# A change to a kernel

A Trainium2 kernel in raw Bass. Each change is traced through the code before it is run; then its result is given, and at the end why.

## The inputs

From the reference program:

~~~python
D_MODEL = 1024
BATCH = 1
SEQ = 256
DEPTH = 2
A_WIDTH = D_MODEL // 2
A_HEAD_DIM = 128
A_HEADS = A_WIDTH // A_HEAD_DIM
A_CHUNK = 64
B_WIDTH = D_MODEL - A_WIDTH
B_HEAD_DIM = 64
B_HEADS = B_WIDTH // B_HEAD_DIM
B_CONFIGS = ((128, 1), (512, 4), (2048, 16))
EVEN_IN = 5 * A_WIDTH + 3 * B_WIDTH
C_HEADS = 8
C_HEAD_DIM = D_MODEL // C_HEADS // 2
C_Q_BLOCK = 128
ODD_IN = 3 * D_MODEL
D_FF = 2816
N_EXPERTS = 8
TOP_K = 2
ROPE_THETA = 10000.0
LN_EPS = 1e-5
RMS_EPS = 1e-5
MASK_VALUE = -1e30
MIN_FORGET = 1e-30
DEEPNORM_ALPHA = (2 * DEPTH) ** 0.25
DEEPNORM_BETA = (8 * DEPTH) ** -0.25
N_EVEN = (DEPTH + 1) // 2
N_ODD = DEPTH // 2
F32 = jnp.float32
kernel_name = 'hybrid_hgrn2_dilated_diffattn_moe_encoder'
_drawn_inputs = setup_inputs
def setup_inputs(seed: int = 0) -> dict:
    key = jax.random.key(seed)
    keys = iter(jax.random.split(key, 32))
    D = D_MODEL
    beta = DEEPNORM_BETA
    def normal(shape, scale):
        return jax.random.normal(next(keys), shape, F32) * scale
    def gain(shape):
        return 1.0 + normal(shape, 0.02)
    even_cols = jnp.concatenate([jnp.ones((3 * A_WIDTH,), F32), jnp.full((A_WIDTH,), beta, F32),
                                 jnp.ones((A_WIDTH + 2 * B_WIDTH,), F32), jnp.full((B_WIDTH,), beta, F32)])
    odd_cols = jnp.concatenate([jnp.ones((2 * D,), F32), jnp.full((D,), beta, F32)])
    return {
        'x': normal((BATCH, SEQ, D), 1.0),
        'ev_w_in': normal((N_EVEN, D, EVEN_IN), D ** -0.5) * even_cols,
        'ev_lb_logits': normal((N_EVEN, A_WIDTH), 0.5),
        'ev_hgrn_norm': gain((N_EVEN, A_HEAD_DIM)),
        'ev_w_out': normal((N_EVEN, D, D), beta * D ** -0.5),
        'ev_ln1_g': gain((N_EVEN, D)),
        'ev_ln1_b': normal((N_EVEN, D), 0.02),
        'ev_w1': normal((N_EVEN, D, D_FF), beta * D ** -0.5),
        'ev_w3': normal((N_EVEN, D, D_FF), beta * D ** -0.5),
        'ev_w2': normal((N_EVEN, D_FF, D), beta * D_FF ** -0.5),
        'ev_ln2_g': gain((N_EVEN, D)),
        'ev_ln2_b': normal((N_EVEN, D), 0.02),
        'od_w_in': normal((N_ODD, D, ODD_IN), D ** -0.5) * odd_cols,
        'od_lambda': normal((N_ODD, 4, C_HEAD_DIM), 0.1),
        'od_subln': gain((N_ODD, 2 * C_HEAD_DIM)),
        'od_w_out': normal((N_ODD, D, D), beta * D ** -0.5),
        'od_ln1_g': gain((N_ODD, D)),
        'od_ln1_b': normal((N_ODD, D), 0.02),
        'od_router': normal((N_ODD, D, N_EXPERTS), D ** -0.5),
        'od_w1': normal((N_ODD, N_EXPERTS, D, D_FF), beta * D ** -0.5),
        'od_w3': normal((N_ODD, N_EXPERTS, D, D_FF), beta * D ** -0.5),
        'od_w2': normal((N_ODD, N_EXPERTS, D_FF, D), beta * D_FF ** -0.5),
        'od_ln2_g': gain((N_ODD, D)),
        'od_ln2_b': normal((N_ODD, D), 0.02),
    }
def setup_inputs(seed=0):
    import zlib
    import numpy as np
    out = dict(_drawn_inputs(seed))
    spreads = {}
    factors = {'ev_hgrn_norm': 8.0,
     'ev_ln2_g': 2.701,
     'od_lambda': 8.0,
     'od_subln': 37.427,
     'od_ln1_g': 7.564,
     'od_ln1_b': 16.445,
     'od_ln2_g': 22.649,
     'od_ln2_b': 23.264,
     'ev_ln2_b': 2.831}
    for name, (base, spread) in spreads.items():
        noise = np.random.default_rng([zlib.crc32(name.encode()), seed]).standard_normal(out[name].shape)
        drawn = base * np.exp(spread * noise) if base else spread * noise
        out[name] = __import__('jax').numpy.asarray(drawn.astype(out[name].dtype))
    for name, factor in factors.items():
        out[name] = (out[name] * factor).astype(out[name].dtype)
    return out
~~~

## The kernel

This version passes the check below. Parts that the changes do not touch are left out, as marked.

~~~python
import math
from contextlib import ExitStack
import numpy as np
import concourse.bass as bass
from concourse import mybir
ALU = mybir.AluOpType
ACT = mybir.ActivationFunctionType
AX_X = mybir.AxisListType.X
F32 = mybir.dt.float32
F32R = mybir.dt.float32r
U8 = mybir.dt.uint8
I32 = mybir.dt.int32
P = 128
S, D = 256, 1024
NT = S // P
KD = D // P
# ... lines 17 to 21 left out
NE = 8
# ... lines 23 to 32 left out
NB = 512
UB = 6
TILE = 3 * NB
NH = FF - (UB - 1) * NB
GT = 4
RAW = 2 * GT
G_SQ = [(2, NB)] * GT
THIRDS = ((0, 3), (3, 3), (6, 2))
UP_END = (6, 12, 18, 24, 30, 33)
# ... lines 42 to 66 left out
def constants():
# ... lines 68 to 80 left out
    before = np.broadcast_to((e[None, :] < e[:, None]).astype(np.float32).reshape(1, -1), (P, NE * NE))
# ... lines 82 to 88 left out
def trunk(nc, a, c, out):
    with ExitStack() as ctx:
        sem = lambda name: ctx.enter_context(nc.semaphore(name))
# ... lines 92 to 106 left out
        whi = [own(f"whi{i}", [P, TILE], F32R) for i in range(GT)]
        wlo = [own(f"wlo{i}", [P, TILE], F32R) for i in range(GT)]
        x = own("x", [P, NT, D])
        xT_at = cur[0]
        xT_hi = own("xT_hi", [P, KD, S], F32R)
        xT_lo = own("xT_lo", [P, KD, S], F32R)
        small = own("small", [P, 3, P])
        ident, earlier, slots = small[:, 0, :], small[:, 1, :], small[:, 2, :]
        rope = own("rope", [P, NT, 2, BD // 2])
        stat = own("stat", [P, NT, 2, 6])
        mv = own("mv", [P, NT, 2])
        ln_rs = own("ln_rs", [P, NT])
        neg_half = own("neg_half", [P, 8])
        router = own("router", [P, KD, NE])
        before = own("before", [P, NE, NE])
# ... lines 122 to 174 left out
        xn, m2 = at("xn", [P, NT, D], F32, after_gains)
# ... lines 176 to 181 left out
        pick, m9 = at("pick", [P, NT, P], F32, m8)
# ... lines 183 to 185 left out
        xT_f, m14 = at("xT_f", [P, KD, S], F32, m5)
        route, m16 = at("route", [P, 12, NT, NE], F32, m13)
        cmp, m17 = at("cmp", [P, 2, NT, NE, NE], F32, m16)
        ones, m19 = at("ones", [P, P], F32, m17)
        seat, m20 = at("seat", [P, NT, 2 * NE], F32, m19)
# ... lines 191 to 202 left out
        psum = ctx.enter_context(nc.psum_tensor("psum", [P, 8, 512], F32))
        raw_full = [sem(f"raw_full{i}") for i in range(RAW)]
        late_full = sem("late_full")
        hi_done, lo_done, tile_used = sem("hi_done"), sem("lo_done"), sem("tile_used")
        const_in, small_in, band_in, lb_in = sem("const_in"), sem("small_in"), sem("band_in"), sem("lb_in")
        x_in = [sem(f"x_in{t}") for t in range(NT)]
        lev_in, vec_in, gain_in, rope_in = (sem(n) for n in ("lev_in", "vec_in", "gain_in", "rope_in"))
        dve_link, pool_link = sem("dve_link"), sem("pool_link")
        t_ps, t_hi, t_lo = sem("t_ps"), sem("t_hi"), sem("t_lo")
        in_act, in_dve = sem("in_act"), sem("in_dve")
        ln_mv, ln_rstd = sem("ln_mv"), sem("ln_rstd")
        ln_done0, ln_done1, mix_done = sem("ln_done0"), sem("ln_done1"), sem("mix_done")
        up_silu, up_h = sem("up_silu"), sem("up_h")
        ht_ps, ht_hi, ht_lo = sem("ht_ps"), sem("ht_hi"), sem("ht_lo")
        g_sig, g_k, g_f, g_ln, g_hi, g_lo, g_lev = (sem(n) for n in ("g_sig", "g_k", "g_f", "g_ln", "g_hi", "g_lo", "g_lev"))
        gate_c = sem("gate_c")
        lb_e, lb_d = sem("lb_e"), sem("lb_d")
        rope_done = sem("rope_done")
        bt_ps, bt_act, bt_dve, bq_ps, bq_move = (sem(n) for n in ("bt_ps", "bt_act", "bt_dve", "bq_ps", "bq_move"))
        b_s, b_nm, b_p, b_n, b_tp, b_te, b_av = (sem(n) for n in ("b_s", "b_nm", "b_p", "b_n", "b_tp", "b_te", "b_av"))
        ht2_ps, ht2_act, ht2_dve = sem("ht2_ps"), sem("ht2_act"), sem("ht2_dve")
        e_ps, e_exp, e_qk, s_ps, s_copy, s_mask, o_ps = (sem(n) for n in ("e_ps", "e_exp", "e_qk", "s_ps", "s_copy", "s_mask", "o_ps"))
        r_sq, r_ms, r_rs = (sem(n) for n in ("r_sq", "r_ms", "r_rs"))
        rope2_pool = sem("rope2_pool")
# ... lines 227 to 234 stand in the diff
        rows_in, y_sent, back_in0, back_in1, back_used = (sem(n) for n in ("rows_in", "y_sent", "back_in0", "back_in1", "back_used"))
        m_silu, m_h, m_tp, m_thi, m_tlo, m_yhi, m_ylo, m_sc, m_acc = (
            sem(n) for n in ("m_silu", "m_h", "m_tp", "m_thi", "m_tlo", "m_yhi", "m_ylo", "m_sc", "m_acc"))
        on_kept, heads_out = sem("on_kept"), sem("heads_out")
        ones_set, sub_in, lm_in, lam_s, vec_zero = (sem(n) for n in ("ones_set", "sub_in", "lm_in", "lam_s", "vec_zero"))
        rows_done, out_sent = sem("rows_done"), sem("out_sent")
        def turned_at(i):
            return 4 * i if i < 2 else 4 * i - 2
# ... lines 243 to 255 left out
        def by_bank(xT, b):
            return xT[:, 4 * (b % 2):4 * (b % 2) + 4, (b // 2) * P:(b // 2 + 1) * P]
        def rawv(par, j, kc, n):
            return raw[GT * par + j][:, 0:kc * n].rearrange("p (k n) -> p k n", n=n)
        def load_group(sp, q, par, shapes, srcs, first=False):
# ... lines 261 to 264 left out
        def split_hi(act, q, par, shapes, js=range(GT), first=False, into=whi, since=1, twice=0):
            for j in js:
                kc, n = shapes[j]
                act.wait_ge(raw_full[GT * par + j], 16 * (q + 1) + 16 * twice * loads_twice(GT * par + j))
                if not first:
                    act.wait_ge(tile_used, 2 * GT * q + GT * (par - since) + j + 1)
                nc.scalar.copy(into[j][:, 0:kc * n], raw[GT * par + j][:, 0:kc * n]).then_inc(hi_done, 1)
        def split_lo(dve, q, par, shapes, js=range(GT), high=whi, into=wlo):
            for j in js:
                kc, n = shapes[j]
                dve.wait_ge(hi_done, 2 * GT * q + GT * par + j + 1)
                nc.vector.tensor_tensor(into[j][:, 0:kc * n], raw[GT * par + j][:, 0:kc * n],
                                        high[j][:, 0:kc * n].bitcast(F32), ALU.subtract).then_inc(lo_done, 1)
# ... lines 278 to 284 left out
        def high_part(act, q0, m, i, from_late=False, behind_late=False, into=None, free=GT):
            if from_late:
                act.wait_ge(late_full, 16 * len(IN_LATE))
            else:
                act.wait_ge(raw_full[i % RAW], landed(q0, m, i) - (16 if behind_late and i % RAW in [l % RAW for l in IN_LATE] else 0))
            if free:
                act.wait_ge(tile_used, RAW * q0 + i + 1 - free)
            n = N_ROWS[i % N_FF] * NB
            src = late[i] if from_late else raw[i % RAW]
            nc.scalar.copy((whi if into is None else into)[i % GT][:, 0:n], src[:, 0:n]).then_inc(hi_done, 1)
        def low_part(dve, q0, i, from_late=False, high=None, into=None):
            dve.wait_ge(hi_done, RAW * q0 + i + 1)
            n = N_ROWS[i % N_FF] * NB
            src = late[i] if from_late else raw[i % RAW]
            nc.vector.tensor_tensor((wlo if into is None else into)[i % GT][:, 0:n], src[:, 0:n],
                                    (whi if high is None else high)[i % GT][:, 0:n].bitcast(F32), ALU.subtract).then_inc(lo_done, 1)
        def ff_products(pe, q0, i, rows):
            pe.wait_ge(lo_done, RAW * q0 + i + 1)
            w_h, w_l = tile_row(whi[i % GT], i), tile_row(wlo[i % GT], i)
# ... lines 304 to 310 left out
        def group_used(q, par):
            return 2 * GT * q + GT * (par + 1)
        def tile_products(pe, q, par, j, kc, n, k0, lhs, outs, first_k, last_k):
            pe.wait_ge(lo_done, 2 * GT * q + GT * par + j + 1)
            hi, lo = lhs
            for kk in range(kc):
                k = k0 + kk
                w_h = whi[j][:, kk * n:(kk + 1) * n]
                w_l = wlo[j][:, kk * n:(kk + 1) * n]
# ... lines 320 to 324 left out
        Q_IN, Q_OUT, Q_UP, Q_DN, Q_IN2, Q_OUT2, Q_MOE = 0, 4, 5, 9, 11, 14, 15
# ... lines 326 to 360 left out
        TURNS = [(0, 4, 6, 1), (4, 4, 7, 2), (8, 4, 6, 3), (12, 4, 7, 4), (16, 4, 6, 5), (20, 2, 3, None)]
# ... lines 362 to 379 left out
        def q_moe(n):
            return Q_MOE + 6 * n
# ... lines 382 to 424 left out
        def _(pool):
            n_link = [0]
            def link(ins):
                n_link[0] += 1
                ins.then_inc(pool_link, 1)
                pool.wait_ge(pool_link, n_link[0])
# ... lines 431 to 443 left out
            def rotate(src, t, tmp, done):
                n = src.shape[1] // 32
                both = src.rearrange("p (n c) -> p n c", c=32)
# ... lines 447 to 491 left out
            pool.dma_start(sent[P:NE * P, :].rearrange("(r p) d -> p r d", p=P),
                           rows[:, None, :].broadcast_to([P, NE - 1, D])).then_inc(zero_out, 16)
# ... lines 494 to 509 left out
            nc.gpsimd.tensor_tensor(sq2, on2, on2, ALU.mult).then_inc(h_sq, 1)
            for g in range(3):
                pool.wait_ge(h_ms, g + 1)
                rsqrt(*(group_stat(v, g).rearrange("p t h -> p (t h)") for v in (hrs, hms)), 1.0 / AD).then_inc(h_pw, 1)
            ln_rsqrt(2)
            pool.wait_ge(ln_done1, 3)
            nc.gpsimd.memset(ones[:], 1.0).then_inc(ones_set, 1)
# ... lines 517 to 523 stand in the diff
                                        xn[:, i % NT, :], None).then_inc(sent_out, 16)
            pool.wait_ge(sent_out, 32 * NT)
            def load_rows(e):
                if e > 1:
                    pool.wait_ge(m_ga, 2 * e)
# ... lines 529 to 536 left out
            pool.wait_ge(m_ga, 2 * NE)
            for i in range(2 * NT):
                if i >= 2:
                    pool.wait_ge(back_used, i - 1)
                pool.indirect_dma_start(y_out[:] if i % 2 else rows[:], None, done_rows,
                                        bass.IndirectOffsetOnAxis(ap=row_from[:, i:i + 1], axis=0)).then_inc(back_in1 if i % 2 else back_in0, 16)
            ln_rsqrt(3)
        @block.scalar
        def _(act):
            def transposed_hi(i, bs=range(4)):
# ... lines 547 to 554 stand in the diff
                nc.scalar.copy(dst[:, 0, bass.ds(col, NB)], psum[:, 2 * par, :]).then_inc(in_act, 1)
                if to_end:
                    split_hi(act, *nxt, G_SQ, js=LATE, twice=twice)
            def even_block(b):
                q, par = Q_IN + b // 2, b % 2
                nxt = (q, 1) if par == 0 else (q + 1, 0)
                in_block(q, par, proj, b * NB, nxt, to_end=b < 7)
# ... lines 562 to 653 left out
            for b in range(UB):
                first = UP_END[b - 1] if b else 0
# ... lines 656 to 701 left out
            def move_maps(h):
# ... lines 703 to 705 left out
                nc.scalar.copy(aT[h % 2][:].rearrange("p s t -> p (s t)"), psum[:, 4 + h % 2, :]).then_inc(c_te, 1)
            map_exps(0)
            map_exps(1)
            for h in range(CH):
# ... lines 710 to 712 left out
                if h == 3:
                    act.wait_ge(c_av, 4)
                    nc.scalar.copy(on2, psum[:, 6:8, :].rearrange("p t (h c) -> p t h c", h=4)).then_inc(on_kept, 1)
# ... lines 716 to 718 left out
            for t in range(NT):
                act.wait_ge(t_ps, turned_at(4) + t + 1)
                nc.scalar.copy(by_bank(xT_hi, 2 * t), psum[:, 4 + t, :].rearrange("p (k s) -> p k s", s=P)).then_inc(t_hi, 1)
            act.wait_ge(c_av, 8)
            act.wait_ge(h_ms, 1)
            nc.scalar.activation(sq2[:, :, 0:2], psum[:, 3, :].rearrange("p (t h c) -> p t h c", t=NT, h=2), ACT.Square).then_inc(r_sq, 1)
            def mixed_hi(g):
                act.wait_ge(t_ps, turned_at(4) + 2 + g)
                nc.scalar.copy(turned_heads(xT_hi, g), psum[:, 3 + g, :]).then_inc(t_hi, 1)
            mixed_hi(1)
# ... lines 729 to 740 stand in the diff
                for b in range(2):
                    act.wait_ge(m_ga, 2 * n + b + 1)
                    nc.scalar.copy(xe_hi[:, 4 * b:4 * b + 4, :].rearrange("p k s -> p (k s)"), psum[:, 4 + b, :]).then_inc(m_ga_hi, 1)
            def keep_map(n):
                act.wait_ge(m_gt, n - NE + 2)
                nc.scalar.copy(put[:], psum[:, 7, 2 * P:4 * P]).then_inc(m_put_r, 1)
                nc.scalar.copy(slot_gate[:], psum[:, 7, 0:1]).then_inc(m_put_r, 1)
            def turn_hi(n, g):
                k0, kc, bank, _ = TURNS[g]
                act.wait_ge(m_tp, 6 * n + g + 1)
                nc.scalar.copy(hTe_hi[:, k0:k0 + kc, :].rearrange("p k s -> p (k s)"), psum[:, bank, 0:kc * P]).then_inc(m_thi, 1)
# ... lines 752 to 755 left out
            def block_e(n, b, tile0=0, last=False, again=False):
                end = tile0 + UP_END[b]
                high_parts(n, range((tile0 + UP_END[b - 1] if b else tile0) + GT, end + GT - 1), last, again)
                act.wait_ge(tile_used, RAW * q_moe(n) + end)
                act.wait_ge(m_h, UB * n + tile0 // N_FF * UB + b + 1)
# ... lines 761 to 763 left out
            def expert(n, last, again=False):
# ... lines 765 to 773 left out
                for half, first, end in ((0, N_UP + GT, HALF0_END), (1, HALF0_END + GT - 1, N_FF)):
                    high_parts(n, range(first, end + GT - 1), last, again)
                    act.wait_ge(tile_used, RAW * q_moe(n) + end)
# ... lines 777 to 780 left out
                    else:
                        act.wait_ge(y_sent, 16 * (n + 1))
                        nc.scalar.copy(y_out[:, cols], psum[:, 2 * half, :]).then_inc(m_yhi, 1)
                if not last:
                    high_parts(n, [N_FF + GT - 1], last, again)
# ... lines 786 to 792 stand in the diff
            expert(NE - 1, True)
            act.wait_ge(more_set, 1)
            flag = act.value_load(more[0:1, 0:1], min_val=0, max_val=1)
            with act.If(flag):
                with act.Fori(NE, 2 * NE) as n:
# ... lines 798 to 803 left out
        def _(dve):
            n_link = [0]
            def link(ins):
                n_link[0] += 1
                ins.then_inc(dve_link, 1)
                dve.wait_ge(dve_link, n_link[0])
            def transposed_lo(i, bs=range(4)):
                for b in bs:
                    dve.wait_ge(t_hi, moved_at(i) + b + 1)
                    nc.vector.tensor_tensor(by_bank(xT_lo, b), psum[:, 4 + b, :].rearrange("p (k s) -> p k s", s=P),
                                            by_bank(xT_hi, b).bitcast(F32), ALU.subtract).then_inc(t_lo, 1)
            def residual(bank, half, t):
                v = x[:, t, half * NB:(half + 1) * NB]
                link(nc.vector.scalar_tensor_tensor(v, v, ALPHA, psum[:, bank + t, :], ALU.mult, ALU.add))
# ... lines 818 to 828 stand in the diff
            def end_and_begin(i, q, bank, rest=None):
                dve.wait_ge(rows_done, i + 1)
                residual(bank, 1, 0)
                mean_var(0)
                normalize(i, 0)
                dve.wait_ge(tile_used, group_used(q, 1))
                residual(bank, 1, 1)
                mean_var(1)
                transposed_lo(i + 2, (0, 1))
                normalize(i, 1)
# ... lines 839 to 859 stand in the diff
                nc.vector.tensor_copy(dst[:, 1, bass.ds(col, NB)], psum[:, 2 * par + 1, :]).then_inc(in_dve, 1)
                if to_end:
                    split_lo(dve, *nxt, G_SQ, js=LATE)
            def even_block(b):
                q, par = Q_IN + b // 2, b % 2
                in_block(q, par, proj, b * NB, (q, 1) if par == 0 else (q + 1, 0), to_end=b < 7)
            sBv = sB[:].rearrange("p t (d c) -> p (t d) c", d=2)
            sAv = sA[:].rearrange("p t (d c) -> p (t d) c", d=2)
            lb = lbs[:, 0:1, :].broadcast_to([P, 4, 512])
            one_lb = lbs[:, 1:2, :].broadcast_to([P, 4, 512])
# ... lines 870 to 875 left out
            nc.vector.tensor_tensor(lbs[:, 0, :], lbs[:, 0, :], lbs[:, 0, :], ALU.subtract).then_inc(lb_d, 1)
# ... lines 877 to 884 left out
            nc.vector.tensor_tensor(sBv, sBv, one_lb, ALU.mult).then_inc(g_k, 1)
# ... lines 886 to 1010 left out
            for b in range(UB):
                first = UP_END[b - 1] if b else 0
# ... lines 1013 to 1093 left out
            def mixed_lo(g):
                dve.wait_ge(t_hi, moved_at(4) + 2 + g)
                nc.vector.tensor_tensor(turned_heads(xT_lo, g), psum[:, 3 + g, :], turned_heads(xT_hi, g).bitcast(F32),
                                        ALU.subtract).then_inc(t_lo, 1)
# ... lines 1098 to 1113 left out
            for t in range(NT):
                dve.wait_ge(t_hi, moved_at(4) + t + 1)
                nc.vector.tensor_tensor(by_bank(xT_lo, 2 * t), psum[:, 4 + t, :].rearrange("p (k s) -> p k s", s=P),
                                        by_bank(xT_hi, 2 * t).bitcast(F32), ALU.subtract).then_inc(t_lo, 1)
            mean_squares(2)
            normal_heads(1)
            mixed_lo(1)
            normal_heads(2)
            mixed_lo(2)
            split_lo(dve, Q_OUT2, 1, G_SQ)
# ... lines 1124 to 1165 stand in the diff
                                            xe_hi[:, dst, :].rearrange("p k s -> p (k s)").bitcast(F32),
                                            ALU.subtract).then_inc(m_ga_lo, 1)
            def turn_lo(n, g):
                k0, kc, bank, _ = TURNS[g]
                dve.wait_ge(m_thi, 6 * n + g + 1)
                nc.vector.tensor_tensor(hTe_lo[:, k0:k0 + kc, :].rearrange("p k s -> p (k s)"), psum[:, bank, 0:kc * P],
                                        hTe_hi[:, k0:k0 + kc, :].rearrange("p k s -> p (k s)").bitcast(F32),
                                        ALU.subtract).then_inc(m_tlo, 1)
            def low_parts(n, tiles, last=False, end=False):
                for i in tiles:
                    if i < N_FF or not last:
                        low_part(dve, q_moe(n), i, from_late=end and i in IN_LATE)
            def block_e(n, b, tile0=0, last=False, end=False):
# ... lines 1179 to 1182 left out
                nc.vector.tensor_tensor(h_e[:, b * NB:b * NB + w], silu_e[:, b % 2, 0:w], src, ALU.mult).then_inc(m_h, 1)
                low_parts(n, [stop + GT - 1], last, end)
            def add_half(n, half):
                cols = slice(half * NB, (half + 1) * NB)
                dve.wait_ge(m_sc, 2 * (n - NE + 1) + half + 1)
                nc.vector.tensor_tensor(x[:, :, cols], x[:, :, cols], psum[:, 4 + 2 * half:6 + 2 * half, :],
                                        ALU.add).then_inc(m_acc, 1)
            def statistics(half):
                dve.wait_ge(m_acc, 2 + half)
# ... lines 1192 to 1202 left out
            def expert(n, e, last, end=False):
# ... lines 1204 to 1214 left out
                for half, first, stop in ((0, N_UP + GT, HALF0_END), (1, HALF0_END + GT - 1, N_FF)):
# ... lines 1216 to 1223 left out
                    if last:
                        cols = slice(half * NB, (half + 1) * NB)
                        dve.wait_ge(m_yhi, 2 * n + half + 1)
                        nc.vector.scalar_tensor_tensor(y_lo[:, cols], psum[:, 2 * half, :], slot_gate[:],
                                                       y_hi[:, cols].bitcast(F32), ALU.mult, ALU.subtract).then_inc(m_ylo, 1)
                if last:
                    add_half(n, 1)
# ... lines 1231 to 1245 stand in the diff
            nc.vector.tensor_scalar(route[:, EB, 0, :], slots[:, 0:NE], float(P), -1.0, ALU.mult, ALU.add)
            link(nc.vector.tensor_scalar(flat(ROW), flat(POS), float(P), float((NE - 1) * P), ALU.is_gt, ALU.mult))
            link(nc.vector.tensor_tensor(flat(ROW), flat(ROW), flat(POS), ALU.add))
            link(nc.vector.tensor_tensor(route[:, ROW], route[:, ROW], route[:, EB, 0:1, :].broadcast_to([P, NT, NE]), ALU.add))
            def by_rank(plane, i):
                for r in range(2):
                    ins = nc.vector.scalar_tensor_tensor(flat(R0 + r), flat(GTR), float(r), flat(plane), ALU.is_equal, ALU.mult)
                link(ins)
                link(nc.vector.tensor_reduce(disp[:, i, :], route[:, R0:R0 + 2].rearrange("p r t e -> p (r t) e"), AX_X, ALU.add))
            by_rank(ROW, 0)
            nc.vector.tensor_scalar(row_from[:], disp[:, 0, :], float(ZERO_ROW), None, ALU.min)
            nc.vector.tensor_copy(row_to[:], disp[:, 0, :]).then_inc(m_idx, 1)
# ... lines 1258 to 1264 stand in the diff
            link(nc.vector.tensor_tensor(route[:, GATE], route[:, EXS], route[:, TOP, :, 2:3].broadcast_to([P, NT, NE]), ALU.mult))
            by_rank(GATE, 1)
            with dve.Fori(0, NE - 1) as n:
                expert(n, n, False)
            expert(NE - 1, NE - 1, True, end=True)
            statistics(1)
            flag = dve.value_load(more[0:1, 0:1], min_val=0, max_val=1)
            with dve.If(flag):
# ... lines 1273 to 1279 left out
                dve.wait_ge(m_acc, 2 * NE + 3)
# ... lines 1281 to 1289 left out
        def _(pe):
            def transpose_chunks(src, ts=range(NT), norm=None, mixed=None):
                for t in ts:
                    if mixed is not None:
                        pe.wait_ge(mix_done, mixed + t + 1)
                    if norm is not None:
                        pe.wait_ge(ln_done1 if t else ln_done0, norm + 1)
                    for kb in range(2):
                        for kk in range(4):
                            ins = nc.tensor.transpose(psum[:, 4 + 2 * t + kb, kk * P:(kk + 1) * P], src(4 * kb + kk, t), ident)
                        ins.then_inc(t_ps, 1)
            def last_group(q, shapes, k0s, lhs, bank, last_k, high=whi, low=wlo):
                hi, lo = lhs
                for t in range(NT):
                    for j, (kc, n) in enumerate(shapes):
                        if t == 0:
                            pe.wait_ge(lo_done, 2 * GT * q + GT + j + 1)
                        for kk in range(kc):
                            k = k0s[j] + kk
                            w_h = high[j][:, kk * n:(kk + 1) * n]
                            w_l = low[j][:, kk * n:(kk + 1) * n]
# ... lines 1311 to 1314 left out
                        if t == NT - 1:
                            ins.then_inc(tile_used, 1)
                    if t == 0:
                        ins.then_inc(rows_done, 1)
            def x_chunk(k, t):
                return x[:, t, k * P:(k + 1) * P]
            def begin_stage(i, q, shapes, k0s, outs):
                transpose_chunks(x_chunk, ts=(0,), norm=i)
                for t in range(NT):
                    for j in range(GT):
                        if t == 0:
                            pe.wait_ge(lo_done, 2 * GT * q + j + 1)
                        kc, n = shapes[j]
                        pe.wait_ge(t_lo, moved_at(i + 2) + 2 * t + 1 + (k0s[j] + kc - 1) // 4)
                        for kk in range(kc):
                            k = k0s[j] + kk
                            w_h, w_l = (w[j][:, kk * n:(kk + 1) * n] for w in (whi, wlo))
                            ps = outs(j, t)
                            nc.tensor.matmul(ps, xT_hi[:, k, t * P:(t + 1) * P], w_h, start=(k == 0), stop=False)
                            nc.tensor.matmul(ps, xT_hi[:, k, t * P:(t + 1) * P], w_l, start=False, stop=False)
                            ins = nc.tensor.matmul(ps, xT_lo[:, k, t * P:(t + 1) * P], w_h, start=False, stop=(k == KD - 1))
                        if t == NT - 1:
                            ins.then_inc(tile_used, 1)
# ... lines 1338 to 1354 stand in the diff
                    if i == 2:
                        pe.wait_ge(ht2_dve if hp else ht2_act, 1)
                    for hh in range(2):
                        for t in range(NT):
                            h = 2 * hp + hh
                            src = proj[:, t, h * AD:(h + 1) * AD] if i == 0 else sB[:, t, (i - 1) * 512 + h * AD:(i - 1) * 512 + (h + 1) * AD]
                            ins = nc.tensor.transpose(psum[:, 4 + 2 * i % 4 + hp, hh * S + t * P:hh * S + t * P + P], src, ident)
# ... lines 1362 to 1415 left out
            def scores(n):
# ... lines 1417 to 1422 left out
                for hh in range(2):
                    for i in range(2):
                        dst = psum[:, 4 + n % 2, hh * S + i * P:hh * S + i * P + P]
                        ts, tt = (i, 1 - i) if li == 0 else (i, i)
# ... lines 1427 to 1511 left out
            def ff_rows(i):
# ... lines 1513 to 1516 left out
                bank = 4 * (i // 6 % 2) + 2 * (i // 3 % 2) if i < UP_END[-2] else 6
# ... lines 1518 to 1608 left out
            for t in range(NT):
# ... lines 1610 to 1612 left out
                ins.then_inc(t_ps, 1)
            def turn_heads(g):
                pe.wait_ge(mix_done, 2 + 2 * g)
                for kk in range(2):
                    k = 2 + 2 * g + kk
                    for t in range(NT):
                        ins = nc.tensor.transpose(psum[:, 3 + g, kk * S + t * P:kk * S + t * P + P], proj2[:, t, k * P:(k + 1) * P], ident)
                ins.then_inc(t_ps, 1)
            for j in range(GT):
                if j != 1:
                    pe.wait_ge(t_lo, moved_at(4) + (2 if j == 0 else j + 1))
                tile_products(pe, Q_OUT2, 0, j, 2, NB, 2 * j, (xT_hi, xT_lo),
                              [(psum[:, t, :], t * P) for t in range(NT)], 0, KD - 1)
# ... lines 1626 to 1658 stand in the diff
                    for t in range(NT):
                        ins = nc.tensor.matmul(psum[:, 4 + k // 4, (k % 4) * P:(k % 4 + 1) * P],
                                               xn[:, t, k * P:(k + 1) * P], pick[:, t, :], start=(t == 0), stop=(t == NT - 1))
                    if k % 4 == 3:
                        ins.then_inc(m_ga, 1)
            def turn_rows(n):
                pe.wait_ge(rows_in, 16 * n)
                for k in range(KD):
                    ins = nc.tensor.transpose(psum[:, 4 + k // 4, (k % 4) * P:(k % 4 + 1) * P], rows[:, k * P:(k + 1) * P], ident)
                    if k % 4 == 3:
                        ins.then_inc(m_ga, 1)
            def place(picks):
                pe.wait_ge(m_pick, picks)
# ... lines 1672 to 1677 left out
            def turn_hidden_e(n, g):
                k0, kc, bank, _ = TURNS[g]
# ... lines 1680 to 1690 left out
            def up_rows(i):
                k0, kc = UP_ROWS[i]
                bank = 2 * (i // 6 % 2) + (i // 3 % 2 if i < UP_END[-2] else 0)
# ... lines 1694 to 1705 left out
            def expert(n, last, end=False):
                for b in range(1, UB):
# ... lines 1708 to 1712 left out
                    if b in TURN_AFTER:
                        g = TURN_AFTER[b]
                        pe.wait_ge(m_h, UB * n + b + 2)
# ... lines 1716 to 1720 left out
                for i in range(N_UP, N_FF):
# ... lines 1722 to 1726 left out
                    ff_products(pe, q_moe(n), i, down_rows(i))
                    if i == N_UP + 1:
                        pe.wait_ge(m_h, UB * n + UB + 2)
                        turn_hidden_e(n, 5)
                if last:
                    scatter(n, 1)
                else:
# ... lines 1734 to 1741 stand in the diff
                expert(n, False)
            expert(NE - 1, True, end=True)
            flag = pe.value_load(more[0:1, 0:1], min_val=0, max_val=1)
            with pe.If(flag):
                with pe.Fori(NE, 2 * NE) as n:
                    pe.wait_ge(m_acc, 2 * n - 2 * NE + 3)
                    gather(n - NE + 3)
# ... lines 1749 to 1758 left out
    arrays, ins, consts = {}, {}, {}
# ... lines 1760 to 1762 left out
        ins[name] = nc.dram_tensor(f"in_{name}", v.shape, mybir.dt.from_np(v.dtype), kind="ExternalInput").ap()
# ... lines 1764 to 1769 left out
~~~

## The check

Each version is built for the chip and then run in the instruction-level simulator with its race detector on. The run must end, and the outputs must be finite and agree with the reference within bounds. A version can fail by a data race, a semaphore race, a deadlock, NaN or inf, wrong values, a read of memory that it has not written, or a refusal by the build. The simulator fills memory that was never written with NaN and refuses most reads of bytes that still belong to an earlier tile.

## Change 1, to the kernel above

~~~diff
--- before.py
+++ after.py
@@ -227,8 +227,9 @@
         h_sq, h_ms, h_pw = sem("h_sq"), sem("h_ms"), sem("h_pw")
         lam_x = sem("lam_x")
         c_s, c_mx, c_e, c_a, c_tp, c_te, c_av = (sem(n) for n in ("c_s", "c_mx", "c_e", "c_a", "c_tp", "c_te", "c_av"))
-        rt_in, bf_in, rx_act, rx_dve, m_lg, m_sel, m_ex, m_d, m_pos, more_set, xn_set = (
-            sem(n) for n in ("rt_in", "bf_in", "rx_act", "rx_dve", "m_lg", "m_sel", "m_ex", "m_d", "m_pos", "more_set", "xn_set"))
+        rt_in, bf_in, rx_act, m_lg, m_sel, m_ex, m_d, m_pos, more_set, xn_set = (
+            sem(n) for n in ("rt_in", "bf_in", "rx_act", "m_lg", "m_sel", "m_ex", "m_d", "m_pos", "more_set", "xn_set"))
+        m_pick0 = sem("m_pick0")
         m_pick, m_ga, m_ga_hi, m_ga_lo, m_put_r, m_gt, m_tot, x_scaled = (
             sem(n) for n in ("m_pick", "m_ga", "m_ga_hi", "m_ga_lo", "m_put_r", "m_gt", "m_tot", "x_scaled"))
         zero_set, zero_out, m_idx, sent_out = (sem(n) for n in ("zero_set", "zero_out", "m_idx", "sent_out"))
@@ -517,7 +518,7 @@
             load_gains(3, "od_ln2_g", "od_ln2_b")
             pool.wait_ge(zero_out, 16)
             pool.wait_ge(y_sent, 16)
-            pool.wait_ge(xn_set, 1)
+            pool.wait_ge(xn_set, NT)
             pool.wait_ge(m_idx, 1)
             for i in range(2 * NT):
                 pool.indirect_dma_start(sent, bass.IndirectOffsetOnAxis(ap=row_to[:, i:i + 1], axis=0),
@@ -547,8 +548,10 @@
                 for b in bs:
                     act.wait_ge(t_ps, turned_at(i) + b + 1)
                     nc.scalar.copy(by_bank(xT_hi, b), psum[:, 4 + b, :].rearrange("p (k s) -> p k s", s=P)).then_inc(t_hi, 1)
-            transposed_hi(0)
-            split_hi(act, Q_IN, 0, G_SQ, first=True)
+            transposed_hi(0, (0, 1))
+            split_hi(act, Q_IN, 0, G_SQ, js=(0,), first=True)
+            transposed_hi(0, (2, 3))
+            split_hi(act, Q_IN, 0, G_SQ, js=(1, 2, 3), first=True)
             def in_block(q, par, dst, col, nxt, to_end=True, twice=0):
                 split_hi(act, *nxt, G_SQ, js=EARLY, twice=twice)
                 act.wait_ge(tile_used, group_used(q, par))
@@ -729,12 +732,15 @@
             split_hi(act, Q_OUT2, 1, G_SQ, js=(0,), twice=1)
             mixed_hi(2)
             split_hi(act, Q_OUT2, 1, G_SQ, js=(1, 2, 3), twice=1)
-            for i in range(GT):
+            for i in range(GT - 1):
                 high_part(act, q_moe(0), 1, i)
-            for b in range(3):
-                act.wait_ge(t_ps, turned_at(5) + b + 1)
-                nc.scalar.copy(by_bank(xT_f, b), psum[:, 4 + b, :].rearrange("p (k s) -> p k s", s=P)).then_inc(rx_act, 1)
-            nc.scalar.copy(xn[:], x[:]).then_inc(xn_set, 1)
+            for t in range(NT):
+                for b in (2 * t, 2 * t + 1):
+                    act.wait_ge(t_ps, turned_at(5) + b + 1)
+                    nc.scalar.copy(by_bank(xT_f, b), psum[:, 4 + b, :].rearrange("p (k s) -> p k s", s=P)).then_inc(rx_act, 1)
+                if t == 0:
+                    high_part(act, q_moe(0), 1, GT - 1)
+                nc.scalar.copy(xn[:, t, :], x[:, t, :]).then_inc(xn_set, 1)
             act.wait_ge(m_d, 1)
             nc.scalar.activation(route[:, 4], route[:, 3], ACT.Exp).then_inc(m_ex, 1)
             def gather_hi(n):
@@ -786,7 +792,7 @@
                     block_e(n, 0, tile0=N_FF)
             gather_hi(0)
             block_e(0, 0)
-            act.wait_ge(xn_set, 1)
+            act.wait_ge(xn_set, NT)
             nc.scalar.activation(x[:], x[:], ACT.Copy, scale=ALPHA).then_inc(x_scaled, 1)
             with act.Fori(0, NE - 1) as n:
                 expert(n, False)
@@ -818,11 +824,13 @@
                 link(nc.vector.bn_stats(stat[:, t, half, :], v))
             def mean_var(t):
                 nc.vector.bn_aggr(mv[:, t, :], stat[:, t, :, :].rearrange("p a b -> p (a b)")).then_inc(ln_mv, 1)
-            def normalize(i, t):
+            def normalize(i, t, between=None):
                 v = x[:, t, :]
                 dve.wait_ge(gain_in, 32 * (i + 1))
                 dve.wait_ge(ln_mv, NT * i + t + 1)
                 link(nc.vector.scalar_tensor_tensor(v, v, mv[:, t, 0:1], gains[:, 0, :], ALU.subtract, ALU.mult))
+                if between:
+                    between()
                 dve.wait_ge(ln_rstd, NT * i + t + 1)
                 nc.vector.scalar_tensor_tensor(v, v, ln_rs[:, t:t + 1], gains[:, 1, :], ALU.mult,
                                                ALU.add).then_inc(ln_done1 if t else ln_done0, 1)
@@ -839,21 +847,13 @@
                 if rest:
                     split_lo(dve, *rest, js=LATE)
                 transposed_lo(i + 2, (2, 3))
-            def end_of_stage(i, q, bank, q_next):
-                for t in range(NT):
-                    if t == 0:
-                        dve.wait_ge(rows_done, i + 1)
-                    else:
-                        dve.wait_ge(tile_used, group_used(q, 1))
-                    residual(bank, 1, t)
-                    mean_var(t)
-                    normalize(i, t)
-                low_part(dve, q_next, 0)
             def sum_squares(r, sq):
                 dve.wait_ge(r_sq, r + 1)
                 nc.vector.tensor_reduce(vec[:, 32:40].rearrange("p (t h) -> p t h", h=4), sq, AX_X, ALU.add).then_inc(r_ms, 1)
-            transposed_lo(0)
-            split_lo(dve, Q_IN, 0, G_SQ)
+            transposed_lo(0, (0, 1))
+            split_lo(dve, Q_IN, 0, G_SQ, js=(0,))
+            transposed_lo(0, (2, 3))
+            split_lo(dve, Q_IN, 0, G_SQ, js=(1, 2, 3))
             def in_block(q, par, dst, col, nxt, to_end=True):
                 split_lo(dve, *nxt, G_SQ, js=EARLY)
                 dve.wait_ge(tile_used, group_used(q, par))
@@ -1124,42 +1124,55 @@
             dve.wait_ge(tile_used, group_used(Q_OUT2, 0))
             for t in range(NT):
                 residual(0, 0, t)
-            end_of_stage(2, Q_OUT2, 2, q_moe(0))
             LG, GTR, TOP, DIF, EXS, SEL, GATE, POS = range(8)
-            dve.wait_ge(t_ps, turned_at(6))
-            nc.vector.tensor_copy(by_bank(xT_f, 3), psum[:, 7, :].rearrange("p (k s) -> p k s", s=P)).then_inc(rx_dve, 1)
-            dve.wait_ge(m_lg, 1)
-            link(nc.vector.tensor_copy(route[:, LG], psum[:, 0, 0:NT * NE].rearrange("p (t e) -> p t e", e=NE)))
-            dve.wait_ge(bf_in, 16)
-            both = lambda i: cmp[:, i].rearrange("p t a b -> p (t a b)")
-            other = route[:, LG, :, None, :].broadcast_to([P, NT, NE, NE])
-            mine = route[:, LG, :, :, None].broadcast_to([P, NT, NE, NE])
-            nc.vector.tensor_tensor(cmp[:, 0], other, mine, ALU.is_gt)
-            link(nc.vector.tensor_tensor(cmp[:, 1], other, mine, ALU.is_equal))
-            link(nc.vector.tensor_tensor(cmp[:, 1], cmp[:, 1], before[:, None, :, :].broadcast_to([P, NT, NE, NE]), ALU.mult))
-            link(nc.vector.tensor_tensor(both(0), both(0), both(1), ALU.add))
             flat = lambda i: route[:, i].rearrange("p t e -> p (t e)")
-            link(nc.vector.tensor_reduce(flat(GTR), cmp[:, 0].rearrange("p t a b -> p (t a) b"), AX_X, ALU.add))
-            nc.vector.tensor_scalar(flat(SEL), flat(GTR), 2.0, None, ALU.is_lt).then_inc(m_sel, 1)
+            def compare(t):
+                dve.wait_ge(m_lg, t + 1)
+                link(nc.vector.tensor_copy(route[:, LG, t, :], psum[:, 3 * t, 0:NE]))
+                lg = route[:, LG, t, :]
+                other, mine = lg[:, None, :].broadcast_to([P, NE, NE]), lg[:, :, None].broadcast_to([P, NE, NE])
+                nc.vector.tensor_tensor(cmp[:, 0, t], other, mine, ALU.is_gt)
+                link(nc.vector.tensor_tensor(cmp[:, 1, t], other, mine, ALU.is_equal))
+            def select(t):
+                dve.wait_ge(bf_in, 16)
+                link(nc.vector.tensor_tensor(cmp[:, 1, t], cmp[:, 1, t], before[:], ALU.mult))
+                link(nc.vector.tensor_tensor(cmp[:, 0, t], cmp[:, 0, t], cmp[:, 1, t], ALU.add))
+                link(nc.vector.tensor_reduce(route[:, GTR, t, :], cmp[:, 0, t], AX_X, ALU.add))
+                nc.vector.tensor_scalar(route[:, SEL, t, :], route[:, GTR, t, :], 2.0, None, ALU.is_lt).then_inc(m_sel, 1)
+            def seat_first(t):
+                dve.wait_ge(small_in, 16)
+                dve.wait_ge(m_pos, t + 1)
+                link(nc.vector.tensor_scalar(route[:, POS, t, :], psum[:, 1 - t, NE:2 * NE], 1.0, None, ALU.add))
+                link(nc.vector.tensor_tensor(route[:, POS, t, :], route[:, POS, t, :], route[:, SEL, t, :], ALU.mult))
+                link(nc.vector.tensor_scalar(seat[:, t, 0:NE], route[:, POS, t, :], -1.0, None, ALU.add))
+                nc.vector.tensor_scalar(pick[:, t, :], slots, seat[:, t, 0:1], None, ALU.is_equal).then_inc(m_pick if t else m_pick0, 1)
+            dve.wait_ge(rows_done, 3)
+            residual(2, 1, 0)
+            mean_var(0)
+            normalize(2, 0)
+            dve.wait_ge(tile_used, group_used(Q_OUT2, 1))
+            residual(2, 1, 1)
+            mean_var(1)
+            normalize(2, 1, between=lambda: compare(0))
+            select(0)
+            seat_first(0)
+            nc.vector.memset(mv[:, 0, :], 0.0).then_inc(m_h, 1)
+            nc.vector.memset(mv[:, 1, :], 0.0).then_inc(m_h, 1)
+            nc.vector.memset(stat[:], 0.0).then_inc(m_acc, 1)
+            compare(1)
+            select(1)
             link(nc.vector.tensor_reduce(route[:, TOP, :, 0], route[:, LG], AX_X, ALU.max))
             nc.vector.tensor_tensor(route[:, DIF], route[:, LG], route[:, TOP, :, 0:1].broadcast_to([P, NT, NE]),
                                     ALU.subtract).then_inc(m_d, 1)
-            dve.wait_ge(small_in, 16)
-            dve.wait_ge(m_pos, 1)
-            link(nc.vector.tensor_scalar(flat(POS), psum[:, 1, 0:NT * NE], 1.0, None, ALU.add))
-            link(nc.vector.tensor_tensor(flat(POS), flat(POS), flat(SEL), ALU.mult))
+            seat_first(1)
             def seats(r):
                 link(nc.vector.tensor_scalar(seat[:, :, r * NE:(r + 1) * NE], route[:, POS], -1.0 - r * P, None, ALU.add))
-            seats(0)
             def pick_tokens(n, e):
                 for t in range(NT):
-                    ins = nc.vector.tensor_scalar(pick[:, t, :], slots, seat[:, t, bass.ds(n, 1)], None, ALU.is_equal)
-                if e is None:
-                    ins.then_inc(m_pick, 1)
-                    return
+                    nc.vector.tensor_scalar(pick[:, t, :], slots, seat[:, t, bass.ds(n, 1)], None, ALU.is_equal)
                 nc.vector.tensor_copy(gate_col[:], route[:, GATE, :, bass.ds(e, 1)].rearrange("p t e -> p (t e)")).then_inc(m_pick, 1)
-            def gather_lo(n):
-                for b in range(2):
+            def gather_lo(n, bs=range(2)):
+                for b in bs:
                     dve.wait_ge(m_ga_hi, 2 * n + b + 1)
                     dst = slice(4 * b, 4 * b + 4)
                     nc.vector.tensor_tensor(xe_lo[:, dst, :].rearrange("p k s -> p (k s)"), psum[:, 4 + b, :],
@@ -1231,15 +1244,13 @@
                 else:
                     low_parts(n, [N_FF + GT - 1])
                     block_e(n, 0, tile0=N_FF)
-            pick_tokens(0, None)
+            low_part(dve, q_moe(0), 0)
             dve.wait_ge(m_tot, 1)
             link(nc.vector.tensor_reduce(route[:, TOP, 0, 3:4], psum[:, 2, 0:NE], AX_X, ALU.max))
             nc.vector.tensor_scalar(more[:], route[:, TOP, 0, 3:4], float(P), None, ALU.is_gt).then_inc(more_set, 1)
-            nc.vector.memset(mv[:, 0, :], 0.0).then_inc(m_h, 1)
-            nc.vector.memset(mv[:, 1, :], 0.0).then_inc(m_h, 1)
-            nc.vector.memset(stat[:], 0.0).then_inc(m_acc, 1)
+            gather_lo(0, (0,))
             low_part(dve, q_moe(0), 1)
-            gather_lo(0)
+            gather_lo(0, (1,))
             low_part(dve, q_moe(0), 2)
             low_part(dve, q_moe(0), 3)
             ROW, R0, EB = 8, 9, 11
@@ -1258,7 +1269,7 @@
             block_e(0, 0)
             seats(1)
             dve.wait_ge(m_ex, 1)
-            dve.wait_ge(m_sel, 1)
+            dve.wait_ge(m_sel, NT)
             link(nc.vector.tensor_tensor(route[:, EXS], route[:, EXS], route[:, SEL], ALU.mult))
             link(nc.vector.tensor_reduce(route[:, TOP, :, 1], route[:, EXS], AX_X, ALU.add))
             link(nc.vector.reciprocal(route[:, TOP, :, 2], route[:, TOP, :, 1]))
@@ -1338,17 +1349,27 @@
                         if t == 0 and j == TURN_AT:
                             transpose_chunks(x_chunk, ts=(1,), norm=i)
             TURN_AT = 2
-            def square_block(q, par, bank, turned=None):
-                for j in range(GT):
-                    if turned is not None and 2 * j in (0, 4):
-                        pe.wait_ge(t_lo, turned - 1 + j // 2)
+            def square_block(q, par, bank, first=0):
+                for j in range(first, GT):
                     tile_products(pe, q, par, j, 2, NB, 2 * j, (xT_hi, xT_lo),
                                   [(psum[:, bank + t, :], t * P) for t in range(NT)], 0, KD - 1)
+            def first_tile():
+                pe.wait_ge(lo_done, 1)
+                for t in range(NT):
+                    pe.wait_ge(t_lo, 2 * t + 1)
+                    for k in range(2):
+                        w_h, w_l = (w[0][:, k * NB:(k + 1) * NB] for w in (whi, wlo))
+                        nc.tensor.matmul(psum[:, t, :], xT_hi[:, k, t * P:(t + 1) * P], w_h, start=(k == 0), stop=False)
+                        nc.tensor.matmul(psum[:, t, :], xT_hi[:, k, t * P:(t + 1) * P], w_l, start=False, stop=False)
+                        ins = nc.tensor.matmul(psum[:, t, :], xT_lo[:, k, t * P:(t + 1) * P], w_h, start=False, stop=False)
+                ins.then_inc(tile_used, 1)
+                pe.wait_ge(t_lo, 4)
             pe.wait_ge(const_in, 16)
             for t in range(NT):
                 pe.wait_ge(x_in[t], 16)
                 transpose_chunks(x_chunk, ts=(t,))
-            square_block(Q_IN, 0, 0, turned=4)
+            first_tile()
+            square_block(Q_IN, 0, 0, first=1)
             square_block(Q_IN, 1, 2)
             def queries_keys_hgrn(i):
                 for hp in range(2):
@@ -1626,33 +1647,49 @@
                 if j in (1, 2):
                     turn_heads(j)
             last_group(Q_OUT2, G_SQ, [2 * j for j in range(GT)], (xT_hi, xT_lo), 2, KD - 1)
-            def keep_busy(n, bank):
+            SEL = 5
+            def keep_busy(n):
                 for _ in range(n):
-                    nc.tensor.matmul(psum[:, bank, 0:S], ident, x[:, 0, 0:S], start=True, stop=True)
+                    nc.tensor.matmul(psum[:, 2, 0:S], ident, x[:, 0, 0:S], start=True, stop=True)
+            def router_products(t):
+                for k in range(KD):
+                    if k % 4 == 0:
+                        pe.wait_ge(rx_act, 2 * t + k // 4 + 1)
+                    ins = nc.tensor.matmul(psum[:, 3 * t, 0:NE], xT_f[:, k, t * P:(t + 1) * P], router[:, k, :],
+                                           start=(k == 0), stop=(k == KD - 1))
+                ins.then_inc(m_lg, 1)
+            def gather_half(t, ks):
+                for k in ks:
+                    ins = nc.tensor.matmul(psum[:, 4 + k // 4, (k % 4) * P:(k % 4 + 1) * P],
+                                           xn[:, t, k * P:(k + 1) * P], pick[:, t, :], start=False, stop=(t == NT - 1 and k % 4 == 3))
+                return ins
             pe.wait_ge(rt_in, 16)
-            for t in range(NT):
-                transpose_chunks(x_chunk, ts=(t,), norm=2)
-                keep_busy(2, 2 + t)
-                pe.wait_ge(rx_act, 2 + t)
-                if t:
-                    pe.wait_ge(rx_dve, 1)
-                for k in range(KD):
-                    ins = nc.tensor.matmul(psum[:, 0, t * NE:(t + 1) * NE], xT_f[:, k, t * P:(t + 1) * P], router[:, k, :],
-                                           start=(k == 0), stop=(k == KD - 1))
-                if t:
-                    ins.then_inc(m_lg, 1)
-                keep_busy(4 if t else 1, 2 + t)
-            SEL = 5
-            pe.wait_ge(m_sel, 1)
+            transpose_chunks(x_chunk, ts=(0,), norm=2)
+            keep_busy(2)
+            router_products(0)
+            for b in range(2):
+                nc.tensor.matmul(psum[:, 4 + b, :], earlier[:, 0:1].broadcast_to([P, P]), ident[:, None, :].broadcast_to([P, 4, P]),
+                                 start=True, stop=False)
+            transpose_chunks(x_chunk, ts=(1,), norm=2)
             pe.wait_ge(small_in, 16)
             pe.wait_ge(ones_set, 1)
-            nc.tensor.matmul(psum[:, 1, 0:NE], earlier, route[:, SEL, 0, :], start=True, stop=True)
-            nc.tensor.matmul(psum[:, 1, NE:2 * NE], ones[:], route[:, SEL, 0, :], start=True, stop=False)
-            nc.tensor.matmul(psum[:, 1, NE:2 * NE], earlier, route[:, SEL, 1, :], start=False, stop=True).then_inc(m_pos, 1)
+            pe.wait_ge(m_sel, 1)
+            nc.tensor.matmul(psum[:, 1, NE:2 * NE], earlier, route[:, SEL, 0, :], start=True, stop=True).then_inc(m_pos, 1)
+            nc.tensor.matmul(psum[:, 0, NE:2 * NE], ones[:], route[:, SEL, 0, :], start=True, stop=False)
+            router_products(1)
+            pe.wait_ge(xn_set, 1)
+            pe.wait_ge(m_pick0, 1)
+            gather_half(0, range(0, 4))
+            pe.wait_ge(m_sel, 2)
+            nc.tensor.matmul(psum[:, 0, NE:2 * NE], earlier, route[:, SEL, 1, :], start=False, stop=True).then_inc(m_pos, 1)
+            gather_half(0, range(4, KD))
+            pe.wait_ge(xn_set, NT)
+            pe.wait_ge(m_pick, 1)
+            gather_half(1, range(0, 4)).then_inc(m_ga, 1)
             for t in range(NT):
                 ins = nc.tensor.matmul(psum[:, 2, 0:NE], ones[:], route[:, SEL, t, :], start=(t == 0), stop=(t == NT - 1))
             ins.then_inc(m_tot, 1)
-            keep_busy(2, 3)
+            gather_half(1, range(4, KD)).then_inc(m_ga, 1)
             def gather(picks):
                 pe.wait_ge(m_pick, picks)
                 for k in range(KD):
@@ -1734,8 +1771,6 @@
                     pe.wait_ge(m_yhi, 2 * n + 1)
                     first_block(n + 1)
                     pe.wait_ge(m_yhi, 2 * n + 2)
-            pe.wait_ge(xn_set, 1)
-            gather(1)
             pe.wait_ge(more_set, 1)
             first_block(0)
             with pe.Fori(0, NE - 1) as n:
~~~

### Trace

1. The hunks, in order.
 - Semaphores: `rx_dve` goes, `m_pick0` comes.
 - Pool waits `xn_set` for NT = 2.
 - ACT start: bank copies 0,1, then tile 0, then banks 2,3, then tiles 1-3.
 - ACT before the experts: high parts 0-2, four `xT_f` copies (banks 4-7), high part 3 between, `xn` per t.
 - ACT waits `xn_set` for NT before scaling `x`.
 - DVE: `normalize` gets `between`; `end_of_stage` goes; the start follows ACT's order.
 - DVE routing is split per t: `route`, `cmp`, `seat`, `pick`, banks 0, 1, 3, `m_sel`, `m_pos`. The `mv`/`stat` memsets move up, `low_part` 0 moves down, `gather_lo` is split, and `m_sel` is awaited for NT.
 - PE start: `first_tile` on banks 0, 1.
 - PE routing: zero matmuls on banks 4, 5, router products in banks 0 and 3, positions in banks 1 and 0, `gather_half`, totals in bank 2.
 - PE: the old `xn_set` wait and `gather(1)` go.

2. Start of the kernel. ACT issues `t_hi` 1,2, `hi_done` 1, `t_hi` 3,4, `hi_done` 2-4, and DVE follows in that order. In `first_tile`, t=0 needs k=0,1 of tokens 0-127, which are bank 0's copy: `pe.wait_ge(t_lo, 2 * t + 1)` gives 1. For t=1 it is bank 2's copy, value 3. `lo_done` 1 precedes `t_lo` 3 on DVE, and PE needs them in a compatible order. `pe.wait_ge(t_lo, 4)` covers k=4..7 for tiles 2 and 3. One `tile_used` increment stands for tile 0, then `first=1` does the other three. The accumulation starts at k=0 in banks 0 and 1 and continues. This closes.

3. `xT_f`. `turned_at(5)` is 4*5-2 = 18, so ACT waits for 19, 20, 21, 22. `router_products(0)` waits `rx_act` 1 and 2, `router_products(1)` waits 3 and 4. DVE's former copy of bank 7 is now ACT's b=3. No printed wait on `rx_dve` is left.

4. Can DVE and PE lock? DVE is inside `normalize(2, 1)` at `dve.wait_ge(m_lg, 1)`. That needs PE's `router_products(0)`, which needs `ln_done0` 3 (already issued) and `rx_act` 2. ACT needs only t_ps 20 and its earlier high parts, whose `tile_used` values come from the finished Q_OUT2 group. PE then waits for `ln_done1` 3, which DVE gives after `compare(0)`. `m_sel` 1, `m_pos` 1, `m_pick0`, `m_lg` 2, `m_sel` 2, `m_pos` 2, `m_pick` 1 follow one another. `xn_set` 1 comes after ACT's high part 3, which depends on a load and `tile_used` only. `ones_set` needs `ln_done1` 3, which precedes it. No cycle.

5. Banks 0, 1, 3. `router_products(0)` writes bank 0 columns 0:8; `compare(0)` reads them before `m_sel` 1. PE writes bank 0 columns 8:16 only after `pe.wait_ge(m_sel, 1)`. Bank 1 columns 8:16 get t=0 positions; DVE reads `psum[:, 1 - t, ...]`, bank 1 for t=0 and bank 0 for t=1. The bank 0 group opens with `start=True` and is closed by `start=False, stop=True`, with no other start in bank 0 between. `router_products(1)` goes to bank 3, whose residual was read before `ln_done1` 3. The position formula is earlier@SEL0 for t=0 and ones@SEL0 + earlier@SEL1 for t=1, as before.

6. Bank 2: `keep_busy(2)` comes after `ln_done0` 3, by when `residual(2, 1, 0)` has read bank 2. The totals write it later, and DVE reads after `m_tot`. `first_block(0)` comes after `more_set`, which follows `compare(1)`, `seat_first(1)` and that read.

7. Banks 4 and 5: do the zero matmuls overtake ACT's copies? `router_products(0)` already waited for `rx_act` 2, and PE matmuls complete in program order. Each zero matmul covers all 512 columns with `start=True`, so every bit in the bank is set over data 0 and all later `start=False` products add, which is the rule of the Trainium skill's PSUM page. t=0 and t=1 halves add to the same columns. `m_ga` gets 1 after bank 4 and 2 after bank 5, as ACT expects.

8. Operands of the zero matmul: `earlier[:, 0:1].broadcast_to([P, P])` and `ident[:, None, :].broadcast_to([P, 4, P])`, both fp32 in SBUF, 512 moving columns, one bank. Column 0 of a strictly-earlier matrix is zero, which the position products need too. A stationary step of 0 is not named as illegal in the Trainium skill, and the builder's view of [P, 4, P] against [P, 512] is not printed. The numbers are right.

9. Who writes `earlier` before this read? It is `small[:, 1, :]`. PE's printed waits are `pe.wait_ge(const_in, 16)` before the first transposes with `ident`, and `pe.wait_ge(small_in, 16)` before `earlier` is used. In the old order `small_in` preceded every printed matmul on `earlier`. In the new order the sequence is `router_products(0)`, two matmuls on `earlier[:, 0:1]`, `transpose_chunks(..., ts=(1,), norm=2)`, and only then `pe.wait_ge(small_in, 16)`. The read stands before its wait.

10. Does something else order it? DVE's printed `dve.wait_ge(small_in, 16)` is in `seat_first(0)`, after `select(0)`, so it is later than the zero matmuls and gives PE nothing. ACT and Pool show no wait on `small_in`. The load itself and which rows it fills are left out, but two semaphores for one tensor and waits set next to the first uses of `earlier` and `slots` indicate that `small_in` carries those rows. The Trainium skill's DMA page says completion is not FIFO per issuing engine. The load would have landed long before in time, so values would be right; the missing edge is a race.

11. The rest of DVE. `select` uses `before` after `bf_in`. `GTR` is linked before `SEL`. The POS product reads `SEL` after `m_pos`, which follows `m_sel`. `seat` is linked before `pick`. The memsets of `mv` and `stat` come after both `ln_rstd` waits, so Pool has finished with them. `m_pick` still gets one increment for expert round 0. `seats(1)` reads POS of both t, each linked.

12. `xn`: ACT copies t=0 while DVE may write `x[:, 1]`, disjoint rows. PE waits `xn_set` 1 and 2 before the halves, Pool waits 2, and the scaling of `x` follows both copies. `low_part` 0-3 stay in order and each waits for its `hi_done`. `gather_lo(0, (0,))` waits `m_ga_hi` 1, which needs PE's first half only, and `m_d` was given before.

13. Weighing: deadlock, counts, banks and arithmetic close. The remaining fault is the zero matmuls' read of `earlier` ahead of `small_in`, unordered on every schedule unless an unprinted wait covers it. Next in rank, and weaker, is a builder objection to the broadcast stationary operand. The forecast is a data race on `small` between its load and the first of the two zero matmuls.

Verdict before the run: it fails with a data race (chance of passing: 36 in 100).

### Result

The version passed the check. It also gave the right result on a Trainium2 chip.

## Why change 1 passed

A near version deadlocked:

~~~text
DeadlockException: Deadlock detected!
simulate(): machine quiescent with 20 timeline(s) still parked — deadlock:
  core 0 I-1499: parked on SemWait { wait: SyncWait { sync_type: semaphore, id: 208, ant_name: Some("m_idx"), wait_mode: sem_ge_imm, wait_value: Some(1), wait_reg: None }, receive_overhead_ns: 8 }
  core 0 I-2301: parked on SemWait { wait: SyncWait { sync_type: semaphore, id: 193, ant_name: Some("m_d"), wait_mode: sem_ge_imm, wait_value: Some(1), wait_reg: None }, receive_overhead_ns: 8 }
[cut]
~~~

From that version to this one:

~~~diff
--- before.py
+++ after.py
@@ -1162,4 +1162,7 @@
             compare(1)
             select(1)
+            link(nc.vector.tensor_reduce(route[:, TOP, :, 0], route[:, LG], AX_X, ALU.max))
+            nc.vector.tensor_tensor(route[:, DIF], route[:, LG], route[:, TOP, :, 0:1].broadcast_to([P, NT, NE]),
+                                    ALU.subtract).then_inc(m_d, 1)
             seat_first(1)
             def seats(r):
@@ -1251,7 +1254,4 @@
             low_part(dve, q_moe(0), 2)
             low_part(dve, q_moe(0), 3)
-            link(nc.vector.tensor_reduce(route[:, TOP, :, 0], route[:, LG], AX_X, ALU.max))
-            nc.vector.tensor_tensor(route[:, DIF], route[:, LG], route[:, TOP, :, 0:1].broadcast_to([P, NT, NE]),
-                                    ALU.subtract).then_inc(m_d, 1)
             ROW, R0, EB = 8, 9, 11
             nc.vector.tensor_scalar(route[:, EB, 0, :], slots[:, 0:NE], float(P), -1.0, ALU.mult, ALU.add)
~~~

The easiest place to break was a loop of waits between DVE and ACT through `m_d`. ACT's order is the `xn` copies, then `act.wait_ge(m_d, 1)`, the `ACT.Exp` activation, and only later `gather_hi(0)`, which increments `m_ga_hi`. DVE's `gather_lo(0, (0,))` waits `m_ga_hi` 1. DVE must therefore issue the subtraction with `.then_inc(m_d, 1)` before that call.

The passing version does so: it stands after `select(1)` and before `seat_first(1)`. Its inputs are ready there, since `compare(0)` and `compare(1)` have linked both halves of `route[:, LG]`.

In the near version the same two instructions stood after `low_part(dve, q_moe(0), 3)`, behind both `gather_lo` calls. DVE then waits for ACT's `m_ga_hi` and ACT waits for `m_d`. The message names `m_d` at I-2301. I-1499 on `m_idx` is likely Pool, which needs DVE's later `row_to` copy. The parked DVE wait is in the cut part.

The deciding rule comes from the code: an in-order engine may not wait on a result whose producer waits on its own later instruction.

The other new dependencies close: `m_sel`, `m_pos` and `m_lg` separate the uses of banks 0, 1 and 3, and the zero matmuls open banks 4 and 5 before the `start=False` halves.

The trace in hindsight. Steps 9, 10 and 13 went wrong. They saw `earlier[:, 0:1]` read before `pe.wait_ge(small_in, 16)` and concluded "unordered on every schedule". That `small_in` alone covers those rows was inferred from its name and from where its waits stand. PE also passes `pe.wait_ge(const_in, 16)` before its first transpose, and the printed lines never tie `earlier` to one semaphore, so this was a question and not a certain fault. The run with the race detector on reported no race there; which earlier wait orders the read is not shown by the message.

Step 4 said "No cycle" after listing `m_lg`, `m_sel`, `m_pos` and the picks, without `m_d`, the one link that broke the near version. Step 12 did add that "`m_d` was given before", which is true, but it did not set out the loop. It also said `m_ga_hi` 1 "needs PE's first half only"; it also needs ACT past `m_d`, and PE past `gather_half(0, range(4, KD))` and `m_pick`. The printed ACT and PE orders showed this.

To carry over. When a DVE wait on an ACT result is moved earlier, list every wait ACT passes before giving it and check that DVE's matching increments, such as `m_d` here, are issued first. Treat a read placed before a semaphore wait as a certain race only when the code shows that no earlier wait, on this or another semaphore, covers those bytes.
